# A change to a kernel

A Trainium2 kernel in Tile. Each change is traced through the code before it is run; then its result is given, and at the end why.

## The inputs

From the reference program:

~~~python
D_MODEL = 1024
BATCH = 1
SEQ = 256
DEPTH = 2
GRID_W = 64
ROPE_THETA = 10000.0
EPS = 1e-6
Q_BLOCK = 128
MLA_HEADS = 8
MLA_Q_LORA = 256
MLA_KV_LORA = 128
MLA_NOPE = 64
MLA_ROPE = 32
MLA_V = 64
MLA_QK = MLA_NOPE + MLA_ROPE
GQA_HEADS = 8
GQA_KV_HEADS = 2
GQA_HEAD_DIM = 64
POOL_WINDOWS = (2, 4, 8, 16)
POOL_GROUPS = 4
POOL_GROUP = 128
POOL_WIDTH = POOL_GROUPS * POOL_GROUP
N_BRANCH = 3
MLA_OUT = MLA_HEADS * MLA_V
GQA_OUT = GQA_HEADS * GQA_HEAD_DIM
D_FF = 2816
CONV_W = 3
IN_SIZES = (MLA_Q_LORA, MLA_KV_LORA, MLA_ROPE,
            GQA_HEADS * GQA_HEAD_DIM, GQA_KV_HEADS * GQA_HEAD_DIM, GQA_KV_HEADS * GQA_HEAD_DIM,
            POOL_WIDTH, N_BRANCH * D_MODEL)
IN_WIDTH = (MLA_Q_LORA + MLA_KV_LORA + MLA_ROPE
            + (GQA_HEADS + 2 * GQA_KV_HEADS) * GQA_HEAD_DIM
            + POOL_WIDTH + N_BRANCH * D_MODEL)
PLE_DIM = 256
HEAD_DIM = 64
DIFF_HEADS = 4
DSA_HEADS = 8
IDX_HEADS = 8
IDX_DIM = 64
TOPK_MAX = 256
N_GROUPS = 4
D_EXPERT = 256
def setup_inputs(seed=0):
    out = dict(first_inputs(seed))
    for name, value in second_inputs(seed + 1).items():
        if name != "x":
            out[name + "_2"] = value
    return out
def setup_inputs(seed=0):
    import zlib
    import numpy as np
    out = dict(_drawn_inputs(seed))
    spreads = {}
    factors = {'mla_q_norm_g': 2.944,
     'mla_q_head_g': 2.921,
     'mla_k_head_g': 2.713,
     'gqa_q_head_g': 3.018,
     'gqa_k_head_g': 2.96,
     'ffn_conv_b': 2.801,
     'diff_subln_g_2': 8.0,
     'ln1_g_2': 2.866,
     'ln1_b_2': 2.937,
     'b_route_group_2': 8.0,
     'b_route_expert_2': 8.0,
     'ln2_g_2': 3.539,
     'ln2_b_2': 3.038}
    for name, (base, spread) in spreads.items():
        noise = np.random.default_rng([zlib.crc32(name.encode()), seed]).standard_normal(out[name].shape)
        drawn = base * np.exp(spread * noise) if base else spread * noise
        out[name] = __import__('jax').numpy.asarray(drawn.astype(out[name].dtype))
    for name, factor in factors.items():
        out[name] = (out[name] * factor).astype(out[name].dtype)
    return out
~~~

## The kernel

This version passes the check below. Parts that the changes do not touch are left out, as marked.

~~~python
import math
from contextlib import ExitStack
import numpy as np
import concourse.bass as bass
import concourse.tile as tile
from concourse import mybir
F32 = mybir.dt.float32
F32R = mybir.dt.float32r
I32 = mybir.dt.int32
AF = mybir.ActivationFunctionType
ALU = mybir.AluOpType
AX = mybir.AxisListType
PSUM = bass.MemoryType.PSUM
P = 128
S = 256
D = 1024
DEPTH = 2
DFF = 2816
EPS = 1e-6
LN_EPS = 1e-5
NEG = -1e30
ALPHA = (2 * DEPTH) ** 0.25
CAP = 32
TOPK = 64
# ... lines 25 to 32 stand in the diff
    def __init__(self, net, xf, w_gate, c0, branches, order):
        self.net, self.xf, self.wg, self.c0, self.br, self.order = net, xf, w_gate, c0, branches, order
        self.g, self.m, self.parts = {}, [None, None], None
    def gate(self, b, cb):
        def f():
            net = self.net
            g = self.g[b, cb] = net.big([P, 4, S], name="gate")
            def done(j, ps):
                net.nc.scalar.activation(g[:, 2 * j:2 * j + 2], ps, AF.Tanh, scale=0.5)
            net.proj_feat(self.xf, self.wg, 8, self.c0 + 1024 * b + 512 * cb, done)
        return f
    def add(self, b, cb):
        def f():
            net = self.net
            nc = net.nc
            w, o = self.br[b]
            first, last = b == self.order[0], b == self.order[-1]
            if first:
                self.m[cb] = net.big([P, 4, S], name="m")
            if last and self.parts is None:
                self.parts = net.new_h()
            def done(j, ps):
                g = self.g[b, cb][:, 2 * j:2 * j + 2]
                m = self.m[cb][:, 2 * j:2 * j + 2]
                if first:
                    nc.vector.scalar_tensor_tensor(m, g, 1.0, ps, op0=ALU.add, op1=ALU.mult)
                    return
                u = net.t2([P, 2, S])
                nc.vector.scalar_tensor_tensor(u, g, 1.0, ps, op0=ALU.add, op1=ALU.mult)
                nc.gpsimd.tensor_add(m, m, u)
                if last:
                    hh, ll = (p[:, 4 * cb + 2 * j:4 * cb + 2 * j + 2] for p in self.parts)
                    nc.scalar.activation(hh, m, AF.Copy, scale=0.5)
                    nc.vector.scalar_tensor_tensor(ll, m, 0.5, hh.bitcast(F32), op0=ALU.mult, op1=ALU.subtract)
            net.proj_feat(lambda k: (o[0][:, k], o[1][:, k]), w, 4, 512 * cb, done)
        return f
class Net:
    def __init__(self, ctx, tc, ins, out, ring=6, hl=4, nb4=13, dbg=None):
# ... lines 71 to 77 stand in the diff
        self.b2 = pool("b2", 10)
        self.xp = pool("xp", 1)
        self.tp = pool("tp", 2)
        self.acc = pool("acc", 4, space=PSUM)
        self.w = pool("w", 4, space=PSUM)
        self.n = 0
        self.nsplit = 0
        self.nev = 0
        self.pts = {}
        self.n_ring, self.n_hl = ring, hl
        self.ahead = []
    def nm(self, s):
        self.n += 1
        return f"{s}_{self.n}"
    def big(self, shape, dt=F32, name="b"):
        return self.b4.tile(shape, dt, tag="b4", name=self.nm(name))
    def tmp(self, tag, shape, dt=F32, bufs=None):
        return self.tp.tile(shape, dt, tag=tag, name=self.nm(tag), **({"bufs": bufs} if bufs else {}))
    def t2(self, shape, dt=F32):
        return self.b2.tile(shape, dt, tag="b2", name=self.nm("t2"))
    def pacc(self):
        return self.acc.tile([P, 512], F32, tag="acc", name=self.nm("acc"))
    def pw(self):
        return self.w.tile([P, 512], F32, tag="w", name=self.nm("w"))
    def load_raw(self, src, shape):
        t = self.ring.tile([P, 2048], F32, tag="ring", name=self.nm("ring"))
# ... lines 104 to 112 left out
    def block(self, src):
        w, k0, nk, c0, n = src
        return self.i[w[0]][w[1]][k0 * P:(k0 + nk) * P, c0:c0 + n].rearrange("(k p) f -> p k f", p=P)
    def load_ahead(self, srcs):
        for src in srcs:
            self.ahead.append((src, self.load_raw(self.block(src), src[2::2])))
    def new_parts(self):
        t = self.hl.tile([P, 2, 1024], F32R, tag="HL", name=self.nm("HL"))
        return t[:, 0], t[:, 1]
    def unit(self, src):
# ... lines 123 to 127 left out
        for k in range(0, a, step):
            m = min(step, a - k)
            hv, lv = (t[:, :m * per].rearrange("p (a b) -> p a b", a=m) for t in self.new_parts())
            nc.scalar.copy(hv, v[:, k:k + m])
# ... lines 132 to 136 left out
    def mm3(self, out, a, b, start, stop):
        mm = self.nc.tensor.matmul
        mm(out, a[0], b[0], start=start, stop=False)
        mm(out, a[0], b[1], start=False, stop=False)
        mm(out, a[1], b[0], start=False, stop=stop)
    def proj_tok(self, xs, w, nk, c0, n, done):
        acc = [self.pacc() for _ in range(2)]
        step = min(4, nk)
        for k0 in range(0, nk, step):
            u = self.unit((w, k0, step, c0, n))
            for t in range(2):
                for k in range(step):
                    self.mm3(acc[t][:, :n], xs(k0 + k, t), u[k], k0 + k == 0, k0 + k == nk - 1)
        for t in range(2):
            done(t, acc[t])
    def proj_feat(self, x, w, nk, c0, done):
        n = 2048 // nk
        for c in range(0, 512, n):
            u = self.unit((w, 0, nk, c0 + c, n))
            for j in range(n // 256):
                ps = self.pacc()
                self.feat_pair(ps, x, u, 256 * j)
                done((c + 256 * j) // 256, ps.rearrange("p (a b) -> p a b", a=2))
    def feat_pair(self, ps, x, u, c):
        for f in range(2):
            for k in range(len(u)):
                wt = [part[:, c + f * P:c + (f + 1) * P] for part in u[k]]
                self.mm3(ps[:, f * S:(f + 1) * S], wt, x(k), k == 0, k == len(u) - 1)
    def proj_full(self, xs, srcs, nu, done):
        acc = [[self.pacc() for _ in range(2)] for _ in range(2)]
        for i in range(nu):
            self.full_step(acc, xs, srcs(i), i, nu)
        for t in range(2):
            for c in range(2):
                done(t, c, acc[t][c])
    def full_step(self, acc, xs, src, i, nu):
        u = self.unit(src)
        for t in range(2):
            for c in range(2):
                for k in range(2):
                    wt = [part[:, c * 512:(c + 1) * 512] for part in u[k]]
                    self.mm3(acc[t][c], xs(2 * i + k, t), wt, i == 0 and k == 0, i == nu - 1 and k == 1)
    def to_parts(self, hh, ll, ps, scale=None):
        nc = self.nc
        if scale is None:
            nc.scalar.copy(hh, ps)
            nc.vector.tensor_sub(ll, ps, hh.bitcast(F32))
        else:
            nc.scalar.activation(hh, ps, AF.Identity, scale=scale)
            nc.vector.scalar_tensor_tensor(ll, ps, scale, hh.bitcast(F32), op0=ALU.mult, op1=ALU.subtract)
    def new_h(self):
        h = self.xp.tile([P, 8, S], F32R, tag="hH", name=self.nm("hH"))
        lo = self.xp.tile([P, 8, S], F32R, tag="hL", name=self.nm("hL"))
        return h, lo
    def transpose_x(self, src, gcol=None):
        nc = self.nc
        hh, ll = self.new_h()
        for j in range(4):
            ps = self.pw().rearrange("p (a b) -> p a b", a=2)
            for t in range(2):
                for a in range(2):
                    c = 2 * j + a
                    nc.tensor.transpose(ps[:, a, t * P:(t + 1) * P], src(t)[:, c * P:(c + 1) * P], self.ident)
            if gcol is None:
                self.to_parts(hh[:, 2 * j:2 * j + 2], ll[:, 2 * j:2 * j + 2], ps)
            else:
                for a in range(2):
                    c = 2 * j + a
                    self.to_parts(hh[:, c], ll[:, c], ps[:, a], gcol[:, c:c + 1])
        return hh, ll
    def rms_transpose(self, gcol):
        nc = self.nc
        xn = []
        for t in range(2):
# ... lines 211 to 213 left out
            rs = self.tmp("rs", [P, 1], bufs=4)
# ... lines 215 to 219 left out
    def setup(self):
# ... lines 221 to 226 left out
        self.ident = c[:, C_ID:C_ID + P]
        self.ft = self.cp.tile([P, DEPTH, T_N], F32, name="ft")
        nc.sync.dma_start(self.ft, i["ft"].rearrange("l p n -> p l n"))
        self.ones = self.cp.tile([P, P], F32, name="ones")
# ... lines 231 to 235 left out
        self.nc.sync.dma_start(dst, bass.AP(tensor=src.tensor, offset=src.offset + start, ap=[[0, P], [1, n]]))
# ... lines 237 to 240 left out
    def softmax_T(self, lq, rk, scale, mask=None):
        nc = self.nc
        ps = self.pw()
# ... lines 244 to 247 left out
        mx = self.tmp("mx", [P, 2], bufs=4)
        nm = self.tmp("nm", [P, 2], bufs=4)
# ... lines 250 to 255 left out
        else:
            src = self.t2([P, 512])
            for t in range(2):
                sl = slice(off[t], off[t] + nk[t])
# ... lines 260 to 262 left out
        for t in range(2):
            sl = slice(off[t], off[t] + nk[t])
# ... lines 265 to 267 left out
    def normalise(self, pr, su, causal):
# ... lines 269 to 271 left out
        for t in range(2):
            sl = (slice(0, P) if t == 0 else slice(P, P + S)) if causal else slice(t * S, t * S + S)
# ... lines 274 to 276 left out
        ps = self.pw()
# ... lines 278 to 290 left out
    def rsqrt(self, dst, src, eps):
        nc = self.nc
        nc.gpsimd.tensor_scalar(dst, src, eps, None, op0=ALU.add)
        nc.gpsimd.tensor_tensor(dst, dst, self.half[:, :dst.shape[-1]], op=ALU.pow)
    def evac(self, dst, src):
        self.nev += 1
        if self.nev % 2:
            self.nc.scalar.copy(dst, src)
        else:
            self.nc.vector.tensor_copy(dst, src)
    def pair_out(self, pts, vs, causal, hh, ll):
        nc = self.nc
        ps = self.pw()
# ... lines 304 to 315 left out
        for _, n, i in order:
            seqs[n][i]()
    def first_layer(self, l):
        nc, i = self.nc, self.i
        ft = self.ft[:, l]
# ... lines 321 to 323 left out
        v3 = lambda ap, a: ap.rearrange("p (a b) -> p a b", a=a)
        def tables(cc, ss, n, g, gs):
            t1 = self.tmp(f"T1_{n}", [P, 2, n], bufs=2)
            t2 = self.tmp(f"T2_{n}", [P, 2, n], bufs=2)
# ... lines 328 to 336 left out
        hh, ll = self.rms_transpose(ft[:, T_AN:T_AN + 8])
        xs = lambda k, t: (hh[:, k, t * P:(t + 1) * P], ll[:, k, t * P:(t + 1) * P])
        xf = lambda k: (hh[:, k], ll[:, k])
        def rope(dst, src, tab, t, nh, half, bt, add):
            t1, t2 = tab
# ... lines 342 to 347 left out
        rs = self.tmp("mrs", [P, 2, 3], bufs=1)
# ... lines 349 to 380 left out
        def gqa_q(t, ps):
# ... lines 382 to 392 left out
            tr = self.pw()
# ... lines 394 to 396 left out
        def gqa_kv(t, ps):
# ... lines 398 to 408 left out
            tr = self.pw()
# ... lines 410 to 418 left out
        def head_T(dst, src, t):
            tr = self.pw()
# ... lines 421 to 447 left out
        def up(w, nk, k0, n, fn):
# ... lines 449 to 458 left out
        wp = self.t2([P, 4, P])
        nc.sync.dma_start(wp, i["pool_w"][l].rearrange("g c d -> c g d"))
        def pool_branch():
            po.extend(self.big([P, 4, S], F32R, "po") for _ in range(2))
            pa = self.big([P, 4, 272], name="pa")
            pb = self.big([P, 4, 272], name="pb")
# ... lines 465 to 467 left out
            def done(j, ps):
                self.evac(pa[:, 2 * j:2 * j + 2, 8:264], ps)
            self.proj_feat(xf, w_in, 8, 1184, done)
            add = nc.gpsimd.tensor_add
# ... lines 472 to 527 left out
    def residual(self, mh, ml, w, alpha):
        nc = self.nc
        def done(t, cb, ps):
            xv = self.x[:, t, cb * 512:(cb + 1) * 512]
            if alpha is None:
                nc.vector.tensor_add(xv, xv, ps)
            else:
                nc.vector.scalar_tensor_tensor(xv, xv, alpha, ps, op0=ALU.mult, op1=ALU.add)
        self.proj_full(lambda k, t: (mh[:, k, t * P:(t + 1) * P], ml[:, k, t * P:(t + 1) * P]),
                       lambda u: (w, 2 * u, 2, 0, D), 4, done)
    def ffn(self, l):
        nc, i = self.nc, self.i
        ft = self.ft[:, l]
        hh, ll = self.rms_transpose(ft[:, T_FN:T_FN + 8])
# ... lines 542 to 544 left out
        acc = [[self.pacc() for _ in range(2)] for _ in range(2)]
        parts = {}
        def up(j):
# ... lines 548 to 568 left out
        def down(j):
# ... lines 570 to 577 left out
        for t in range(2):
            for cb in range(2):
                xv = self.x[:, t, cb * 512:(cb + 1) * 512]
                nc.vector.tensor_add(xv, xv, acc[t][cb])
    def dump(self, name, l, t):
        key = f"{name}{l}"
        if key in self.dbg:
            self.nc.sync.dma_start(self.dbg[key], t.bitcast(F32) if t.dtype == F32R else t)
# ... lines 586 to 612 left out
    def second_layer(self, l):
# ... lines 614 to 619 left out
        v3 = lambda ap, a: ap.rearrange("p (a b) -> p a b", a=a)
        hh, ll = self.transpose_x(lambda t: self.x[:, t])
# ... lines 622 to 629 left out
        nc.vector.reduce_sum(lam, prod, axis=AX.X)
# ... lines 631 to 647 left out
        def idx_a(t, ps):
            rope(iq[t][:, :5], v3(ps[:, :320], 5), t, 5)
        def idx_b(t, ps):
            rope(iq[t][:, 5:9], v3(ps[:, :256], 4), t, 4)
            nc.gpsimd.tensor_copy(iq[t][:, 9], iq[t][:, 8])
            nc.vector.tensor_scalar(iw[:, t], ps[:, 256:264], 0.125 * 8 ** -0.5, None, op0=ALU.mult)
            tr, tk = self.pw(), self.pw()
            q = iq[t].rearrange("p h d -> p (h d)")
            for j in range(4):
                nc.tensor.transpose(tr[:, j * P:(j + 1) * P], q[:, j * P:(j + 1) * P], self.ident)
            nc.tensor.transpose(tk[:, :P], q[:, 512:640], self.ident)
            self.evac(iqT[:, :, t * P:(t + 1) * P], v3(tr, 4))
            self.evac(ikT[:, t * P:(t + 1) * P], tk[:, :P])
        mb = self.t2([P, 3 * P])
        score = self.t2([P, 3 * P])
        sls = (slice(0, P), slice(P, 3 * P))
        def idx_scores(t):
            def f():
                n = P * (t + 1)
                sc = score[:, sls[t]]
                for j in range(4):
                    b, hs = 64 * (j % 2), (2 * (j // 2), 2 * (j // 2) + 1)
                    ps = self.pw()[:, :2 * n]
                    for m, h in enumerate(hs):
                        nc.tensor.matmul(ps[:, m * n:(m + 1) * n], iqT[b:b + 64, h, t * P:(t + 1) * P],
                                         ikT[b:b + 64, :n], start=True, stop=True)
                    r = self.t2([P, 512])[:, :2 * n]
                    nc.scalar.activation(r, ps, AF.Relu)
                    for m, h in enumerate(hs):
                        nc.vector.scalar_tensor_tensor(sc, r[:, m * n:(m + 1) * n],
                                                       iw[:, t, 2 * h + j % 2:2 * h + j % 2 + 1],
                                                       cm[:, sls[t]] if j + m == 0 else sc, op0=ALU.mult, op1=ALU.add)
            return f
        def topk(t):
            def f():
                sc, m = score[:, sls[t]], mb[:, sls[t]]
                for n in range(TOPK // 8):
                    m8 = self.tmp("m8", [P, 8], bufs=2)
                    nc.vector.max(m8, sc)
                    nc.vector.match_replace(out=sc, in_to_replace=m8, in_values=sc, imm_value=-3e38)
                nc.vector.tensor_scalar(m, sc, -2e38, NEG, op0=ALU.is_gt, op1=ALU.mult)
# ... lines 689 to 692 left out
        def heads_T(name, c0):
            dst = self.big([P, 4, S], name=name)
            def done(t, ps):
                q = self.t2([P, 8, 64])
                rope(q, v3(ps, 8), t, 8)
                q = q.rearrange("p h d -> p (h d)")
                tr = self.pw()
                for j in range(4):
                    nc.tensor.transpose(tr[:, j * P:(j + 1) * P], q[:, j * P:(j + 1) * P], self.ident)
                self.evac(dst[:, :, t * P:(t + 1) * P], v3(tr, 4))
            self.proj_tok(xs, w_in, 8, c0, 512, done)
            return dst
        def values(name, c0):
            dst = self.big([P, 2, 512], name=name)
            self.proj_tok(xs, w_in, 8, c0, 512, lambda t, ps: self.evac(dst[:, t], ps))
            return dst
        T = {}
        late = lambda fn, name, c0: lambda: T.__setitem__(name, fn(name, c0))
# ... lines 711 to 717 left out
        def alloc(parts, name):
            return lambda: parts.extend(self.big([P, 4, S], F32R, name) for _ in range(2))
        def diff_head(h):
            def f():
                pr, su = [], []
                for b in range(2):
                    p_, s_ = self.softmax_T(lambda t: T["dq"][64 * b:64 * b + 64, h, t * P:(t + 1) * P],
                                            lambda n: T["dk"][64 * b:64 * b + 64, h, :n], 0.125, cm)
                    pr.append(p_)
                    su.append(s_)
                r = self.tmp("r", [P, 2], bufs=4)
                nc.vector.reciprocal(r, su[1])
                nc.vector.scalar_tensor_tensor(r, su[0], nlam, r, op0=ALU.mult, op1=ALU.mult)
                for t in range(2):
                    nc.vector.scalar_tensor_tensor(pr[0][:, sls[t]], pr[1][:, sls[t]], r[:, t:t + 1], pr[0][:, sls[t]],
                                                   op0=ALU.mult, op1=ALU.add)
                pt = self.probs_T(pr[0], True)
                ps = self.pw()
# ... lines 736 to 740 left out
                rs = self.tmp("drs", [P, 2], bufs=2)
                o = self.t2([P, S])
# ... lines 743 to 745 left out
                nc.vector.scalar_tensor_tensor(rs, su[0], 128 * LN_EPS, su[0], op0=ALU.mult, op1=ALU.mult)
                nc.vector.tensor_add(ss, ss, rs)
                nc.gpsimd.tensor_tensor(rs, ss, self.half[:, :2], op=ALU.pow)
                for t in range(2):
                    nc.vector.tensor_scalar(o[:, t * P:(t + 1) * P], ps[:, t * P:(t + 1) * P], rs[:, t:t + 1], None,
                                            op0=ALU.mult)
                tr = self.pw()
                for t in range(2):
                    nc.tensor.transpose(tr[:, t * P:(t + 1) * P], o[:, t * P:(t + 1) * P], self.ident)
                self.to_parts(ya[0][:, h], ya[1][:, h], tr[:, :S], gsub)
# ... lines 756 to 763 left out
                if h % 2:
                    self.pair_out(self.pts, [lambda k, n=n: T["sv"][:, k, 64 * n:64 * n + 64] for n in (h - 1, h)],
                                  True, yb[0][:, j], yb[1][:, j])
            return f
        mg = Merge(self, xf, w_in, 3656, [(("w_branch_diff_2", l), ya), (("w_branch_dsa_2", l), yb)], (0, 1))
        self.weave([alloc(ya, "ya")] + [diff_head(h) for h in range(4)] + [topk(1)],
                   [late(heads_T, "sq", 1536), late(heads_T, "sk", 2048), late(values, "sv", 2560), mg.gate(0, 0)])
        self.weave([alloc(yb, "yb")] + [dsa_head(h) for h in range(8)],
                   [mg.gate(0, 1), mg.add(0, 0), mg.add(0, 1), mg.gate(1, 0), mg.gate(1, 1)])
        mg.add(1, 0)()
# ... lines 774 to 820 stand in the diff
        for t in range(2):
            ps = self.pw()
            for k in range(8):
                nc.tensor.matmul(ps[:, :64], xr[k // 4][:, k % 4, t * P:(t + 1) * P], wr[:, k], start=k == 0,
                                 stop=k == 7)
            nc.vector.tensor_add(g8[:, t, :4], ps[:, :4], rows[:, R_BR:R_BR + 4])
            nc.vector.tensor_add(le[:, t].rearrange("p a b -> p (a b)"), ps[:, 4:36], rows[:, R_BR + 4:R_BR + 36])
        pick = self.tmp("pick", [P, 2, 2, 8], bufs=1)
        nc.gpsimd.memset(pick, 3e38)
        t8 = lambda name: self.tmp(name, [P, 2, 8], bufs=1)
        m8, wk, e8, el, sel, w2 = (t8(n) for n in ("rm8", "rwk", "re8", "rel", "rsel", "rw2"))
        oh = self.tmp("roh", [P, 2, 4], bufs=1)
        sm, den = (self.tmp(n, [P, 2], bufs=1) for n in ("rsm", "rden"))
        pr4 = self.tmp("rp4", [P, 2, 4, 8], bufs=1)
        nmx = self.tmp("rnm", [P, 2, 1], bufs=1)
        def top(src, n, which):
            for t in range(2):
                nc.vector.max(m8[:, t], src[:, t])
            nc.vector.tensor_copy(pick[:, which, :, :n], m8[:, :, :n])
# ... lines 840 to 846 stand in the diff
            nc.scalar.activation(e8[:, t, :4], g8[:, t, :4], AF.Exp, bias=nmx[:, t], accum_out=sm[:, t:t + 1])
        nc.vector.tensor_mul(pr4, le, oh[:, :, :, None].to_broadcast([P, 2, 4, 8]))
# ... lines 849 to 1035 stand in the diff
_LN = ["ln1_g_2", "ln1_b_2", "ln2_g_2", "ln2_b_2"]
def _constants():
    f = np.float32
    c = np.zeros((P, C_N), f)
    p = np.arange(P)
    c[:, C_ID:C_ID + P] = np.eye(P)
    tri = np.where(p[None, :] <= p[:, None], 0.0, NEG).astype(f)
    c[:, C_CM:C_CM + P] = tri
    c[:, C_CM + 2 * P:C_CM + 3 * P] = tri
    c[:, C_TRI:C_TRI + P] = p[:, None] < p[None, :]
    c[:, C_IOTA:C_IOTA + 32] = np.arange(32)
    c[:, C_THR:C_THR + 7] = CAP * np.arange(1, 8)
    t = np.arange(S)
    for cc, cs, rot in ((C_CCM, C_SSM, 32), (C_CCG, C_SSG, 64)):
# ... lines 1050 to 1053 left out
        lay = lambda a: a.reshape(2, P, rot).transpose(1, 0, 2).reshape(P, 2 * rot)
        c[:, cc:cc + 2 * rot] = lay(np.concatenate([co, co], -1))
        c[:, cs:cs + 2 * rot] = lay(np.concatenate([-si, si], -1))
    inv = (f(1.0) / f(500000.0) ** (np.arange(0, 16, 2, dtype=f) / f(16))).astype(f)
    c[:, C_INVF:C_INVF + 16] = np.concatenate([inv, inv])
    for g, w in enumerate((2, 4, 8, 16)):
        n = np.clip(t + w - w // 2, 0, S) - np.clip(t - w // 2, 0, S)
        e = (f(w) / n.astype(f)).astype(f)
        c[:, C_EDGE + 16 * g:C_EDGE + 16 * g + 16] = np.concatenate([e[:8], e[-8:]])[None]
    return c
def _arrays(inputs):
    a = {n: np.ascontiguousarray(inputs[n]) for n in _WEIGHTS + _LN}
    g = {n: np.asarray(v) for n, v in inputs.items()}
    L = DEPTH
    cols = lambda v: v.reshape(L, -1, P).transpose(0, 2, 1)
# ... lines 1069 to 1075 stand in the diff
        [qh, kh, swap(qh[:, 64:]), swap(kh[:, 64:]), gq, gk, swap(gq), swap(gk),
         g["diff_lambda_2"].reshape(L, 256), g["b_route_group_2"], g["b_route_expert_2"]], -1)
    a["wr"] = np.concatenate([g["w_route_group_2"], g["w_route_expert_2"],
                              np.zeros((L, D, 28), g["w_route_group_2"].dtype)], -1)
    a["pT"] = g["p_2"][:, 0].transpose(0, 2, 1)
    a["pos"] = g["positions_2"][0].reshape(2, P).T
    a["const"] = _constants()
    return {n: np.ascontiguousarray(v) for n, v in a.items()}
def program(tc, ins, out, dbg=None):
    with ExitStack() as ctx:
# ... lines 1086 to 1092 left out
def kernel(**inputs):
# ... lines 1094 to 1099 left out
    out = nc.dram_tensor("out_x", (1, S, D), F32, kind="ExternalOutput").ap()
# ... lines 1101 to 1104 left out
~~~

## The check

Each version is built for the chip and then run in the instruction-level simulator with its race detector on. The run must end, and the outputs must be finite and agree with the reference within bounds. A version can fail by a data race, a semaphore race, a deadlock, NaN or inf, wrong values, a read of memory that it has not written, or a refusal by the build. The simulator fills memory that was never written with NaN and refuses most reads of bytes that still belong to an earlier tile. Tile gives a tile its slot at its first write; tiles of one tag take their slots in the order in which the code first writes them, while other ready work may be reordered; a deadlock over slots is found when the kernel is built.

## Change 1, to the kernel above

~~~diff
--- before.py
+++ after.py
@@ -25,8 +25,8 @@
 C_ID, C_CM, C_TRI, C_IOTA, C_THR = 0, 128, 512, 640, 672
 C_CCM, C_SSM, C_CCG, C_SSG, C_INVF, C_EDGE = 680, 744, 808, 936, 1064, 1080
 C_N = 1144
-T_AN, T_FN, T_PS, T_CW, T_CB, T_QN, T_KVN, T_SUB = 0, 8, 16, 20, 152, 196, 198, 199
-T_N = 200
+T_AN, T_FN, T_PS, T_CW, T_CB, T_QN, T_KVN, T_SUB, T_LG, T_LB = 0, 8, 16, 20, 152, 196, 198, 199, 200, 208
+T_N = 216
 R_QH, R_KH, R_QHS, R_KHS, R_GQ, R_GK, R_GQS, R_GKS, R_LAM, R_BR = 0, 96, 192, 224, 256, 320, 384, 448, 512, 768
 R_N = 804
 class Merge:
@@ -71,7 +71,6 @@
         self.tc, self.nc, self.i, self.out, self.dbg = tc, tc.nc, ins, out, dbg or {}
         pool = lambda name, bufs, **k: ctx.enter_context(tc.tile_pool(name=name, bufs=bufs, **k))
         self.cp = pool("cp", 1)
-        self.dram = pool("kept", 1, space=bass.MemoryType.DRAM)
         self.ring = pool("ring", ring)
         self.hl = pool("hl", hl)
         self.b4 = pool("b4", nb4)
@@ -774,47 +773,53 @@
         mg.add(1, 1)()
         self.residual(*mg.parts, ("w_out_2", l), ALPHA)
         self.dump("sr", l, self.x)
-        self.layer_norm(*self.norm_rows(l, "ln1"))
-        self.dump("s1", l, self.x)
         nxt = [(("w_in_2", l + 1), k0, 4, c0, n) for c0, n in ((3072, 320), (3392, 264), (0, 512)) for k0 in (0, 4)]
         ln = self.experts(l, rows, lambda: self.load_ahead(nxt) if l + 1 < DEPTH else None)
         self.layer_norm(*ln)
     def norm_rows(self, l, name):
-        if name == "ln1":
-            g, b = self.big([P, D], name="lng"), self.big([P, D], name="lnb")
-        else:
-            g, b = (self.xp.tile([P, D], F32, tag=t, name=self.nm("ln")) for t in ("hH", "hL"))
+        g, b = self.big([P, D], name="lng"), self.big([P, D], name="lnb")
         self.bcast_row(g, self.i[f"{name}_g_2"], l * D, D)
         self.bcast_row(b, self.i[f"{name}_b_2"], l * D, D)
         return g, b
+    def moments(self, t):
+        nc = self.nc
+        st = self.tmp("st", [P, 2, 6], bufs=2)
+        mv = self.tmp("mv", [P, 2], bufs=2)
+        rs = self.tmp("lrs", [P, 1], bufs=2)
+        for n in range(2):
+            nc.vector.bn_stats(st[:, n], self.x[:, t, n * 512:(n + 1) * 512])
+        nc.vector.bn_aggr(mv, st.rearrange("p a b -> p (a b)"))
+        self.rsqrt(rs, mv[:, 1:2], LN_EPS)
+        return mv[:, 0:1], rs
     def layer_norm(self, g, b):
         nc = self.nc
         for t in range(2):
             x = self.x[:, t]
-            st = self.tmp("st", [P, 2, 6], bufs=2)
-            mv = self.tmp("mv", [P, 2], bufs=2)
-            rs = self.tmp("lrs", [P, 1], bufs=2)
-            for n in range(2):
-                nc.vector.bn_stats(st[:, n], x[:, n * 512:(n + 1) * 512])
-            nc.vector.bn_aggr(mv, st.rearrange("p a b -> p (a b)"))
-            self.rsqrt(rs, mv[:, 1:2], LN_EPS)
-            nc.vector.scalar_tensor_tensor(x, x, mv[:, 0:1], g, op0=ALU.subtract, op1=ALU.mult)
+            mu, rs = self.moments(t)
+            nc.vector.scalar_tensor_tensor(x, x, mu, g, op0=ALU.subtract, op1=ALU.mult)
             nc.vector.scalar_tensor_tensor(x, x, rs, b, op0=ALU.mult, op1=ALU.add)
     def experts(self, l, rows, ahead):
         nc, i = self.nc, self.i
         c = self.c
         v3 = lambda ap, a: ap.rearrange("p (a b) -> p a b", a=a)
+        ft = self.ft[:, l]
+        gain = lambda k: (ft[:, T_LG + k:T_LG + k + 1], ft[:, T_LB + k:T_LB + k + 1])
         wr = self.t2([P, 8, 64])
-        nc.sync.dma_start(wr, i["wr"][l].rearrange("(k p) f -> p k f", p=P))
-        x = self.x
+        nc.sync.dma_start(wr, i["wr"][l].rearrange("(p c) f -> p c f", p=P))
+        g1, b1 = self.norm_rows(l, "ln1")
+        z = [self.big([P, 8, P], name="z") for _ in range(2)]
+        for t in range(2):
+            mu, rs = self.moments(t)
+            nc.vector.tensor_scalar(z[t], self.x[:, t].rearrange("q (p c) -> q c p", c=8), mu, rs, op0=ALU.subtract,
+                                    op1=ALU.mult)
         xr = [self.big([P, 4, S], name="xr") for _ in range(2)]
         for j in range(4):
             ps = self.pw()
-            for t in range(2):
-                for a in range(2):
-                    k = 2 * j + a
-                    nc.tensor.transpose(ps[:, a * S + t * P:a * S + (t + 1) * P], x[:, t, k * P:(k + 1) * P], self.ident)
-            self.evac(xr[j // 2][:, 2 * (j % 2):2 * (j % 2) + 2], v3(ps, 2))
+            for a in range(2):
+                for t in range(2):
+                    nc.tensor.transpose(ps[:, a * S + t * P:a * S + (t + 1) * P], z[t][:, 2 * j + a], self.ident)
+            for a in range(2):
+                self.affine(xr[j // 2][:, 2 * (j % 2) + a], ps[:, a * S:(a + 1) * S], *gain(2 * j + a))
         g8 = self.tmp("g8", [P, 2, 8], bufs=1)
         le = self.tmp("le", [P, 2, 4, 8], bufs=1)
         nc.gpsimd.memset(g8, NEG)
@@ -840,7 +845,7 @@
             for t in range(2):
                 nc.vector.match_replace(out=wk[:, t], in_to_replace=pick[:, which, t], in_values=src[:, t],
                                         imm_value=-3e38)
-            nc.vector.tensor_scalar(nmx, m8[:, :, :1], -1.0, None, op0=ALU.mult)
+            nc.gpsimd.tensor_scalar(nmx, m8[:, :, :1], -1.0, None, op0=ALU.mult)
         top(g8, 1, 0)
         nc.vector.tensor_scalar(oh, wk[:, :, :4], -2e38, None, op0=ALU.is_lt)
         for t in range(2):
@@ -849,187 +854,184 @@
         nc.vector.reduce_sum(el, pr4.rearrange("p t g e -> p t e g"), axis=AX.X)
         top(el, 2, 1)
         nc.vector.tensor_scalar(sel, wk, -2e38, None, op0=ALU.is_lt)
-        for t in range(2):
-            nc.scalar.activation(e8[:, t], el[:, t], AF.Exp, bias=nmx[:, t])
-        nc.vector.tensor_mul(w2, sel, e8)
-        nc.vector.reduce_sum(den, w2, axis=AX.X)
-        nc.vector.tensor_mul(den, den, sm)
-        nc.vector.reciprocal(den, den)
-        nc.vector.tensor_mul(w2, w2, den[:, :, None].to_broadcast([P, 2, 8]))
-        comb = self.tmp("comb", [P, 2, 32], bufs=1)
         mask = self.tmp("mask", [P, 2, 32], bufs=1)
         for t in range(2):
-            ohb = oh[:, t, :, None].to_broadcast([P, 4, 8])
-            nc.vector.tensor_mul(v3(mask[:, t], 4), ohb, sel[:, t, None, :].to_broadcast([P, 4, 8]))
-            nc.gpsimd.tensor_mul(v3(comb[:, t], 4), ohb, w2[:, t, None, :].to_broadcast([P, 4, 8]))
+            nc.vector.tensor_mul(v3(mask[:, t], 4), oh[:, t, :, None].to_broadcast([P, 4, 8]),
+                                 sel[:, t, None, :].to_broadcast([P, 4, 8]))
         ps = self.pw()
         mm = mask.rearrange("p t e -> p (t e)")
         nc.tensor.matmul(ps[:, :64], c[:, C_TRI:C_TRI + P], mm, start=True, stop=True)
         nc.tensor.matmul(ps[:, 64:128], self.ones, mm, start=True, stop=True)
-        cnt = self.tmp("cnt", [P, 4, 32], bufs=1)
-        nc.vector.tensor_copy(cnt, v3(ps[:, :128], 4))
         place = self.tmp("place", [P, 2, 32], bufs=1)
+        cnt = self.tmp("cnt", [P, 2, 32], bufs=1)
         nc.vector.tensor_scalar(place, mask, -1e4, 1e4, op0=ALU.mult, op1=ALU.add)
-        nc.vector.tensor_add(place, place, cnt[:, :2])
-        nc.vector.tensor_add(place[:, 1], place[:, 1], cnt[:, 2])
-        nc.gpsimd.tensor_add(cnt[:, 2], cnt[:, 2], cnt[:, 3])
+        nc.vector.tensor_add(place, place, v3(ps[:, :64], 2))
+        nc.vector.tensor_copy(cnt, v3(ps[:, 64:128], 2))
+        nc.vector.tensor_add(place[:, 1], place[:, 1], cnt[:, 0])
+        oneh = self.one_hots(place)
+        comb = self.tmp("comb", [P, 2, 32], bufs=1)
+        for t in range(2):
+            nc.scalar.activation(e8[:, t], el[:, t], AF.Exp, bias=nmx[:, t])
+        nc.gpsimd.tensor_mul(w2, sel, e8)
+        nc.vector.reduce_sum(den, w2, axis=AX.X)
+        nc.vector.tensor_mul(den, den, sm)
+        nc.vector.reciprocal(den, den)
+        nc.gpsimd.tensor_mul(w2, w2, den[:, :, None].to_broadcast([P, 2, 8]))
+        for t in range(2):
+            nc.gpsimd.tensor_mul(v3(comb[:, t], 4), oh[:, t, :, None].to_broadcast([P, 4, 8]),
+                                 w2[:, t, None, :].to_broadcast([P, 4, 8]))
+        nc.gpsimd.tensor_add(cnt[:, 0], cnt[:, 0], cnt[:, 1])
         mx = self.tmp("emx", [P, 1], bufs=1)
-        nc.vector.reduce_max(mx, cnt[:, 2], axis=AX.X)
+        nc.vector.reduce_max(mx, cnt[:, 0], axis=AX.X)
         over = self.tmp("over", [P, 7], bufs=1)
         nc.vector.tensor_scalar(over, c[:, C_THR:C_THR + 7], mx, None, op0=ALU.is_lt)
         nc.vector.reduce_sum(mx, over, axis=AX.X)
         more = self.tmp("more", [P, 1], I32, bufs=1)
         nc.vector.tensor_copy(more, mx)
-        kept = self.dram.tile([P, 2, D], F32, tag="kept", name=self.nm("kept"))
-        nc.sync.dma_start(kept, x)
-        xg, st, cs = self.slots(self.token_parts(x), place, comb)
-        self.embed(l, xr)
-        self.expert_pass(l, xg, st, cs)
+        for t in range(2):
+            x = self.x[:, t]
+            nc.vector.scalar_tensor_tensor(v3(x, P), z[t].rearrange("q c p -> q p c"), ALPHA, v3(g1, P), op0=ALU.mult,
+                                           op1=ALU.mult)
+            nc.vector.scalar_tensor_tensor(x, b1, ALPHA, x, op0=ALU.mult, op1=ALU.add)
+        slot = 0
+        def weights(src):
+            nonlocal slot
+            n = slot % (self.n_ring + self.n_hl + 2) - self.n_ring
+            slot += 1
+            if n < 0:
+                t = self.ring.tile([P, 2, D], F32, tag="ring", name=self.nm("we"))
+            elif n < self.n_hl:
+                t = self.hl.tile([P, 2, D], F32, tag="HL", name=self.nm("we"))
+            else:
+                t = self.xp.tile([P, 2, D], F32, tag=("hH", "hL")[n - self.n_hl], name=self.nm("we"))
+            nc.sync.dma_start(t, src)
+            return t
+        def spare(src):
+            t = self.hl.tile([P, 2, D], F32, tag="HL", name=self.nm("we"))
+            nc.sync.dma_start(t, src)
+            return t
+        self.expert_pass(l, z, oneh, comb, gain, weights, self.embed(l, xr, weights))
         ln = self.norm_rows(l, "ln2")
         ahead()
         n = nc.values_load(more[0:1, 0:1], min_val=0, max_val=7)
         with self.tc.If(n > 0):
             with self.tc.For_i(0, n, 1):
                 nc.vector.tensor_scalar(place, place, -float(CAP), None, op0=ALU.add)
-                again = self.hl.tile([P, 2, D], F32, tag="HL", name=self.nm("again"))
-                nc.sync.dma_start(again, kept)
-                xg, st, cs = self.slots(self.token_parts(again), place, comb)
-                self.expert_pass(l, xg, st, cs, spare=True)
+                self.expert_pass(l, z, self.one_hots(place), comb, gain, spare)
         return ln
-    def token_parts(self, x):
-        nc = self.nc
-        xe = []
-        for t in range(2):
-            h, lo = (v.rearrange("q (c p) -> q c p", c=8) for v in self.new_parts())
-            src = x[:, t].rearrange("q (p c) -> q c p", c=8)
-            nc.scalar.copy(h, src)
-            nc.vector.tensor_sub(lo, src, h.bitcast(F32))
-            xe.append((h, lo))
-        return xe
-    def slots(self, xe, place, comb):
-        nc = self.nc
-        c = self.c
-        oneh, sw = [], []
-        for t in range(2):
-            s = self.big([P, 32, CAP], F32R, "oneh")
-            nc.vector.tensor_tensor(s, c[:, None, C_IOTA:C_IOTA + CAP].to_broadcast([P, 32, CAP]),
-                                    place[:, t, :, None].to_broadcast([P, 32, CAP]), op=ALU.is_equal)
-            oneh.append(s.rearrange("p e c -> p (e c)"))
-            w = self.big([P, 32, CAP], name="sw")
-            nc.gpsimd.tensor_mul(w, s.bitcast(F32), comb[:, t, :, None].to_broadcast([P, 32, CAP]))
-            sw.append(w.rearrange("p e c -> p (e c)"))
-        xg = []
-        for k in range(8):
-            g = self.big([P, 32 * CAP], name="xg")
-            for hf in range(2):
+    def affine(self, dst, src, scale, offset):
+        self.nev += 1
+        if self.nev % 2:
+            self.nc.scalar.activation(dst, src, AF.Identity, scale=scale, bias=offset)
+        else:
+            self.nc.vector.tensor_scalar(dst, src, scale, offset, op0=ALU.mult, op1=ALU.add)
+    def one_hots(self, place):
+        out = []
+        for t in range(2):
+            s = self.big([P, 32, CAP], name="oneh")
+            self.nc.vector.tensor_tensor(s, self.c[:, None, C_IOTA:C_IOTA + CAP].to_broadcast([P, 32, CAP]),
+                                         place[:, t, :, None].to_broadcast([P, 32, CAP]), op=ALU.is_equal)
+            out.append(s)
+        return out
+    def expert_pass(self, l, z, oneh, comb, gain, weights, after_first=None):
+        nc = self.nc
+        mm = nc.tensor.matmul
+        flat = lambda ap: ap.rearrange("p a b -> p (a b)")
+        def gather(pair):
+            out = []
+            for j in range(4):
+                if j % 2 == 0:
+                    out.append(self.big([P, 4, S], name="xg"))
                 ps = self.pw()
-                for t in range(2):
-                    for j in range(2):
-                        nc.tensor.matmul(ps, xe[t][j][:, k], oneh[t][:, hf * 512:(hf + 1) * 512], start=t + j == 0,
-                                         stop=t + j == 2)
-                self.evac(g[:, hf * 512:(hf + 1) * 512], ps)
-            xg.append(g)
-        st = []
-        for j in range(2):
-            s = self.big([P, 4, S], F32R, "st")
-            for a in range(2):
-                ps = self.pw()
-                for b in range(2):
-                    g = 4 * j + 2 * a + b
+                for a in range(2):
+                    k = 2 * j + a
                     for t in range(2):
-                        nc.tensor.transpose(ps[:, b * S + t * P:b * S + (t + 1) * P],
-                                            oneh[t][:, g * P:(g + 1) * P].bitcast(F32), self.ident)
-                self.evac(s[:, 2 * a:2 * a + 2], ps.rearrange("p (a b) -> p a b", a=2))
-            st.append(s)
-        cs = self.tmp("cs", [P, 8], bufs=2)
-        ps = self.pw()
-        for g in range(8):
-            for t in range(2):
-                nc.tensor.matmul(ps[:, g:g + 1], sw[t][:, g * P:(g + 1) * P], self.ones[:, :1], start=t == 0,
-                                 stop=t == 1)
-        nc.vector.tensor_copy(cs, ps[:, :8])
-        return xg, st, cs
-    def expert_loads(self, l, spare):
-        i = self.i
-        n = 0
-        def raw(w, e):
-            nonlocal n
-            ring = not spare and n % (self.n_ring + self.n_hl) < self.n_ring
-            p, tag = (self.ring, "ring") if ring else (self.hl, "HL")
-            n += 1
-            t = p.tile([P, 2048], F32, tag=tag, name=self.nm("we"))
-            self.nc.sync.dma_start(t, w[l, e // 8, e % 8].rearrange("(p c) f -> p (c f)", p=P))
-            return t
-        for g in range(8):
-            for w in ("gate", "up", "down"):
-                for e in range(4):
-                    yield raw(i[f"w_exp_{w}_2"], 4 * g + e)
-    def expert_pass(self, l, xg, st, cs, spare=False):
-        nc = self.nc
-        loads = self.expert_loads(l, spare)
-        mm = nc.tensor.matmul
+                        mm(ps[:, a * S:(a + 1) * S], z[t][:, k], flat(oneh[t])[:, pair * S:(pair + 1) * S],
+                           start=t == 0, stop=t == 1)
+                for a in range(2):
+                    self.affine(out[-1][:, 2 * (j % 2) + a], ps[:, a * S:(a + 1) * S], *gain(2 * j + a))
+            return out
+        xg = gather(0)
+        sw = []
+        for t in range(2):
+            s = self.big([P, 32, CAP], name="sw")
+            nc.gpsimd.tensor_mul(s, oneh[t], comb[:, t, :, None].to_broadcast([P, 32, CAP]))
+            sw.append(flat(s))
+        if after_first is not None:
+            after_first()
+        src = lambda w, e: self.i[f"w_exp_{w}_2"][l, e // 8, e % 8].rearrange("(p c) f -> p (c f)", p=P)
+        nxt = None
         for g in range(8):
             ps = self.pacc()
-            for m in range(2):
-                wt = [next(loads) for _ in range(4)]
+            h0 = (g % 2) * P
+            for m, w in enumerate(("gate", "up")):
+                wt = [flat(weights(src(w, 4 * g + e).rearrange("p (a b) -> p a b", a=2))) for e in range(4)]
                 for k in range(8):
                     for e in range(4):
-                        q = slice(32 * e, 32 * e + 32)
-                        mm(ps[q, m * S:(m + 1) * S], xg[k][:, g * P + 32 * e:g * P + 32 * e + 32], wt[e][:, k * S:(k + 1) * S],
+                        mm(ps[32 * e:32 * e + 32, m * S:(m + 1) * S],
+                           xg[k // 4][:, k % 4, h0 + 32 * e:h0 + 32 * e + 32], wt[e][:, k * S:(k + 1) * S],
                            start=k == 0, stop=k == 7, tile_position=(0, 32 * e))
             sil = self.t2([P, S])
             hid = self.t2([P, 2, P])
             nc.scalar.activation(sil, ps[:, :S], AF.Silu)
-            nc.vector.scalar_tensor_tensor(hid, sil.rearrange("s (p c) -> s c p", c=2), cs[:, g:g + 1],
-                                           ps[:, S:].rearrange("s (p c) -> s c p", c=2), op0=ALU.mult, op1=ALU.mult)
+            nc.vector.tensor_mul(hid, sil.rearrange("s (p c) -> s c p", c=2),
+                                 ps[:, S:].rearrange("s (p c) -> s c p", c=2))
             tr = self.pw()
             for j in range(2):
                 nc.tensor.transpose(tr[:, j * P:(j + 1) * P], hid[:, j], self.ident)
-            hT = self.t2([P, S])
-            self.evac(hT, tr[:, :S])
-            wd = [next(loads) for _ in range(4)]
-            yh, yl = self.big([P, D], F32R, "yh"), self.big([P, D], F32R, "yl")
+            for t in range(2):
+                nc.tensor.transpose(tr[:, S + t * P:S + (t + 1) * P], sw[t][:, g * P:(g + 1) * P], self.ident)
+            hs = self.t2([P, 512])
+            self.evac(hs, tr)
+            wd = [weights(src("down", 4 * g + e).rearrange("p (a b) -> p a b", a=2)) for e in range(4)]
+            y = self.big([P, D], name="y")
             for n in range(2):
                 pd = self.pacc()
+                sl = slice(n * 512, (n + 1) * 512)
                 for j in range(2):
                     for e in range(4):
-                        q = slice(32 * e, 32 * e + 32)
-                        mm(pd[q], hT[:, j * P + 32 * e:j * P + 32 * e + 32], wd[e][:, j * D + n * 512:j * D + (n + 1) * 512],
+                        mm(pd[32 * e:32 * e + 32], hs[:, j * P + 32 * e:j * P + 32 * e + 32], wd[e][:, j, sl],
                            start=j == 0, stop=j == 1, tile_position=(0, 32 * e))
-                sl = slice(n * 512, (n + 1) * 512)
-                self.to_parts(yh[:, sl], yl[:, sl], pd)
+                self.evac(y[:, sl], pd)
+            if g % 2 == 0 and g < 6:
+                nxt = gather(g // 2 + 1)
+            elif g % 2:
+                xg = nxt
             for t in range(2):
                 for n in range(2):
                     sl = slice(n * 512, (n + 1) * 512)
                     pb = self.pw()
-                    sg = st[g // 4][:, g % 4, t * P:(t + 1) * P]
-                    mm(pb, sg, yh[:, sl], start=True, stop=False)
-                    mm(pb, sg, yl[:, sl], start=False, stop=True)
+                    mm(pb, hs[:, S + t * P:S + (t + 1) * P], y[:, sl], start=True, stop=True)
                     nc.vector.tensor_add(self.x[:, t, sl], self.x[:, t, sl], pb)
-    def embed(self, l, xr):
+    def embed(self, l, xr, weights):
         nc, i = self.nc, self.i
-        hh, ll = self.new_h()
-        for j in range(2):
-            sl = slice(4 * j, 4 * j + 4)
-            nc.scalar.copy(hh[:, sl], xr[j])
-            nc.vector.tensor_sub(ll[:, sl], xr[j], hh[:, sl].bitcast(F32))
-        p0, ph, pl = self.t2([P, 2, S]), self.t2([P, 2, S], F32R), self.t2([P, 2, S], F32R)
-        nc.sync.dma_start(p0, i["pT"][l].rearrange("(k p) t -> p k t", p=P))
-        nc.scalar.copy(ph, p0)
-        nc.vector.tensor_sub(pl, p0, ph.bitcast(F32))
-        tg = [self.big([P, D], name="tg") for _ in range(2)]
-        def gate(t, n, ps):
-            v = tg[t][:, n * 512:(n + 1) * 512]
-            nc.scalar.activation(v, ps, AF.Tanh, scale=0.5)
-            nc.gpsimd.tensor_scalar(v, v, 0.5, 0.5, op0=ALU.mult, op1=ALU.add)
-        def done(t, n, ps):
-            sl = slice(n * 512, (n + 1) * 512)
-            v, xv = tg[t][:, sl], self.x[:, t, sl]
-            nc.vector.tensor_mul(v, v, ps)
-            nc.vector.scalar_tensor_tensor(xv, xv, ALPHA, v, op0=ALU.mult, op1=ALU.add)
-        tok = lambda a, b: lambda k, t: (a[:, k, t * P:(t + 1) * P], b[:, k, t * P:(t + 1) * P])
-        self.proj_full(tok(hh, ll), lambda u: (("w_ple_gate_2", l), 2 * u, 2, 0, D), 4, gate)
-        self.proj_full(tok(ph, pl), lambda u: (("w_ple_2", l), 0, 2, 0, D), 1, done)
+        pT = self.t2([P, 2, S])
+        nc.sync.dma_start(pT, i["pT"][l].rearrange("(p c) t -> p c t", p=P))
+        wg = [weights(i["w_ple_gate_2"][l].rearrange("(p c) f -> p c f", p=P)[:, 2 * n:2 * n + 2]) for n in range(4)]
+        wp = weights(i["w_ple_2"][l].rearrange("(p c) f -> p c f", p=P))
+        def products():
+            tg = [self.big([P, D], name="tg") for _ in range(2)]
+            def product(lhs, ws, done):
+                acc = [[self.pacc() for _ in range(2)] for _ in range(2)]
+                for k in range(2 * len(ws)):
+                    for t in range(2):
+                        for n in range(2):
+                            nc.tensor.matmul(acc[t][n], lhs(k)[:, t * P:(t + 1) * P],
+                                             ws[k // 2][:, k % 2, n * 512:(n + 1) * 512], start=k == 0,
+                                             stop=k == 2 * len(ws) - 1)
+                for t in range(2):
+                    for n in range(2):
+                        sl = slice(n * 512, (n + 1) * 512)
+                        done(tg[t][:, sl], self.x[:, t, sl], acc[t][n])
+            def gate(v, x, ps):
+                nc.scalar.activation(v, ps, AF.Tanh, scale=0.5)
+                nc.gpsimd.tensor_scalar(v, v, 0.5, 0.5, op0=ALU.mult, op1=ALU.add)
+            def add(v, x, ps):
+                nc.vector.tensor_mul(v, v, ps)
+                nc.gpsimd.tensor_add(x, x, v)
+            product(lambda k: xr[k // 4][:, k % 4], wg, gate)
+            product(lambda k: pT[:, k], [wp], add)
+        return products
 _WEIGHTS = ["x", "w_in", "mla_w_uq", "mla_w_ukv", "pool_w", "w_branch_mla", "w_branch_gqa", "w_branch_pool", "w_out",
             "ffn_w_up", "ffn_w_down", "w_in_2", "w_branch_diff_2", "w_branch_dsa_2", "w_out_2", "w_exp_gate_2",
             "w_exp_up_2", "w_exp_down_2", "w_ple_2", "w_ple_gate_2"]
@@ -1069,7 +1071,8 @@
     a["ft"] = np.concatenate(
         [cols(g["attn_norm_g"]), cols(g["ffn_norm_g"]), cols(g["pool_scale"]),
          cols(g["ffn_conv_w"].reshape(L, -1)), cols(g["ffn_conv_b"]), cols(g["mla_q_norm_g"]),
-         cols(g["mla_kv_norm_g"]), cols(g["diff_subln_g_2"])], -1)
+         cols(g["mla_kv_norm_g"]), cols(g["diff_subln_g_2"]),
+         g["ln1_g_2"].reshape(L, P, 8), g["ln1_b_2"].reshape(L, P, 8)], -1)
     swap = lambda v: np.concatenate([v[:, v.shape[1] // 2:], v[:, :v.shape[1] // 2]], -1)
     qh, kh, gq, gk = g["mla_q_head_g"], g["mla_k_head_g"], g["gqa_q_head_g"], g["gqa_k_head_g"]
     a["rows"] = np.concatenate(
~~~

### Trace

1. Hunks in order.
 - Constants: `T_LG, T_LB = 200, 208`, `T_N = 216`.
 - `Net.__init__`: the DRAM pool goes.
 - `second_layer`: the ln1 `layer_norm` and its dump go. `norm_rows` takes two `b4` tiles. `moments` is split out.
 - `experts`: new `z` (2 `b4` tiles); `xr` comes from `z` through `affine`; `wr` is laid out `(p c)`.
 - Router: `nmx` moves to gpsimd; `cnt` becomes [P,2,32]; the expert exps come after the one-hots; `x` is rewritten from `z`, `g1`, `b1`; `weights` rotates over ring, HL, hH and hL.
 - `expert_pass`: F32 gathers in pairs, `sw` transposed into `hs`, one `y`.
 - `embed`: splits into loads and `products`.
 - `_arrays`: ft gains two blocks of 8.

2. Table widths. The old ft blocks are 8+8+4+132+44+2+1+1 = 200, so ln1_g lands at 200..207 and ln1_b at 208..215. The tile grows by 2·16·4 = 128 bytes per partition, while `cnt` loses 256 and `cs` goes. Space does not grow.

3. Does the feature order match? `z[t]` is `"q (p c) -> q c p"`, so z[q,c,p] is feature 8p+c. The transpose of `z[t][:, k]` puts p on partitions. `reshape(L, P, 8)` gives column k = g[8p+k], and `gain(k)` reads that column. `wr`, `w_ple_gate_2` and the expert gate and up weights all use `(p c)` with c=8, and `wg[k // 2][:, k % 2]` selects c=k. `pT` and `w_ple_2` both use c=2. All agree.

4. Is `x` right after ln1 is folded? `z` = (x−mu)·rs. Then x = ALPHA·z·g1 followed by b1·ALPHA + x, which is ALPHA·LN(x). The old embed applied ALPHA at its add; the new `add` ends in a plain `tensor_add(x, x, v)`. ALPHA enters once. `v3(x, P)` is [P,128,8], matching `"q c p -> q p c"`. Both `moments` and `z` read raw x earlier in the code, so the overwrite is a WAR that Tile orders.

5. Router. `place` adds `ps[:, :64]`, the prefix within each token half. `cnt` copies the totals from `ps[:, 64:128]`; `place[:, 1]` adds `cnt[:, 0]` before gpsimd turns `cnt[:, 0]` into the sum. This matches the old cnt[:,2] and cnt[:,3]. Is `nmx` stale for the later exp? The first exp into `e8[:, t, :4]` uses the group value, `top(el, 2, 1)` rewrites `nmx`, and the second exp reads that. `sm` is kept from the first. Correct.

6. Gather. For pair 0, columns 0..255 of the one-hot are experts 0..7; g=0 uses h0=0 and g=1 uses h0=128. At g=0 `nxt = gather(1)`, at g=1 `xg = nxt`; at g=6 no gather; at g=7 xg becomes a stale nxt that is never read. Pairs 0..3 are gathered at start, g=0, 2 and 4. An empty slot now holds the offset instead of 0. Does that leak? Its column of `sw` is zero, and the final matmul uses `hs[:, S + t * P...]`, the transposed `sw`; y there is finite, so it contributes 0.

7. Combination weights. The old code multiplied hid by `cs`; now `sw` = oneh·comb carries the weight in the last product. It is applied once. `tr` is filled in columns 0..255 by hid and 256..511 by `sw`, so `evac(hs, tr)` reads only written data.

8. PSUM. In `gather` the half a=1 starts a group in the bank of a=0 after that group has ended; per the Trainium skill's page on PSUM, `first_mm` clears bits and not data, so half 0 stays. Then `affine` reads the two halves on ScalarE and VectorE alternately, in one bank. Can they collide? Such reads raise an error unsynchronised, but Tile's bank tracker serialises a same-bank pair of engines within a tensor. `products` uses four separate acc banks, two rounds; round two waits on the tanh reads. The column-tiled matmuls keep one bank across quadrants as before.

9. b4 slots, 13 by default. g1, b1, z×2, xr×2, oneh×2 = 8; g1 and b1 end with the x rewrite, which is issued before `expert_pass`. Then z2+xr2+oneh2+xg2+sw2+tg2 = 12. With y0, 13; nxt follows after `products` has freed xr and tg. In steady state z2+oneh2+sw2+xg2+y1+nxt2 = 11.

10. Slots in the overflow loop: z2+ln2+oneh2+sw2+xg2 = 10, y0 = 11, nxt = 13. Does y1 find a slot? y0's readers are the four `pb` matmuls of g=0, issued before y1's write and needing no b4 slot. The pass-one oneh and sw are released by then. At g=2 the old xg is gone. It fits exactly.

11. Weight slots. With ring 6 and HL 4 the cycle is 12. Embed takes ring 0..4; gate of g=0 takes ring 5 and HL 0..2; up takes HL 3, hH, hL and ring again (call 12). That last waits for `wg[0]`, whose reader is in `products`, earlier on PE than the gate matmuls. The down loads take calls 13..16, freed likewise. hH and hL last held `mg.parts`, read by `residual` before. The last of 5+96 = 101 loads is consumed in g=7. In the loop `spare` has four HL slots: up waits on the gate matmuls, down on up. There is no cycle.

12. Shapes: every `weights` tile is [P,2,1024]. Gate's flat [P,2048] is sliced `k*S`; down's row 2p+j is `wd[e][:, j, sl]`, matching hid's `"s (p c) -> s c p"`. All matmul operands are F32 on both sides, outputs 512 columns or fewer.

13. New engine operands: gpsimd `tensor_scalar` on m8, `tensor_mul` on w2 and `sw`, and `tensor_add` on x touch SBUF only. `scalar_tensor_tensor` over z and g1 has both in SBUF from partition 0. The ScalarE `Identity` takes scale and bias as [P,1] columns, legal for an ACTIVATE. VectorE's two pointer scalars are both F32.

14. Removed waits: the DRAM copy `kept` and its reload are gone; the loop now reads `z`, a live tile until the loop ends. The printed code has no other use of `self.dram`. Lines left out cannot be checked.

15. Forecast: no fault found. The riskiest access is the paired `affine` reads of one PSUM bank, closed by Tile's same-bank ordering; next the exact fit of 13 slots in the loop, closed by the `pb` matmuls that release y. The version is expected to pass.

Verdict before the run: it passes the check (chance of passing: 86 in 100).

### Result

The version deadlocked.

~~~text
DeadlockException: Deadlock detected!
Tile oneh_1851_12282 (needed by I-12268, BassTileConditionalBlock from kernel.py::917) is waiting for a slot of tag 'b4' of pool 'b4' (bufs=13); only 4 of that tag's slots are held (by lnb_1844_12239, lng_1843_12238, z_1569_10828, z_1570_10829), but this control-flow block can't start until as many are free as its body uses.
Tile ring_2147_13861 (needed by I-13862, InstDMACopy from kernel.py::104) is waiting for a slot of tag 'ring' of pool 'ring' (bufs=6); all of that tag's slots are held by ring_1845_12242, ring_1846_12244, ring_1847_12246, ring_1848_12248, ring_1849_12250, ring_1850_12252.
If the tiles on a line above must be live at the same time, raise bufs= for their tag or give some of them another tag.
  line 1104, in kernel: with tile.TileContext(nc) as tc:
~~~

## Trying a fix

The first line says that the conditional block cannot start: four of the 13 `b4` slots are held, by the second-norm rows `lng`, `lnb` and both `z` tiles. Nine are free, so the body must need more. One pass in strict order peaks at nine: `oneh`, `sw`, `xg`, `nxt` in pairs and `y`; a fresh slot for the next `y` already exceeds that. Both rows are read after the block, so they cannot yield. The change moved them from `hH`/`hL` into `b4` and added `z`. The ring line likely follows: six slots hold read-ahead blocks consumed behind the block. A repair must leave `b4` clear across the block; trimming only the rows trusts an unprinted body count. `hH` can carry both rows and `hL` both `z` halves, once `hL` leaves the weight rotation.

~~~diff
--- before.py
+++ after.py
@@ -778,5 +778,9 @@
         self.layer_norm(*ln)
     def norm_rows(self, l, name):
-        g, b = self.big([P, D], name="lng"), self.big([P, D], name="lnb")
+        if name == "ln1":
+            g, b = self.big([P, D], name="lng"), self.big([P, D], name="lnb")
+        else:
+            gb = self.xp.tile([P, 2, D], F32, tag="hH", name=self.nm("ln"))
+            g, b = gb[:, 0], gb[:, 1]
         self.bcast_row(g, self.i[f"{name}_g_2"], l * D, D)
         self.bcast_row(b, self.i[f"{name}_b_2"], l * D, D)
@@ -808,5 +812,6 @@
         nc.sync.dma_start(wr, i["wr"][l].rearrange("(p c) f -> p c f", p=P))
         g1, b1 = self.norm_rows(l, "ln1")
-        z = [self.big([P, 8, P], name="z") for _ in range(2)]
+        zt = self.xp.tile([P, 2, D], F32, tag="hL", name=self.nm("z"))
+        z = [v3(zt[:, t], 8) for t in range(2)]
         for t in range(2):
             mu, rs = self.moments(t)
@@ -897,5 +902,5 @@
         def weights(src):
             nonlocal slot
-            n = slot % (self.n_ring + self.n_hl + 2) - self.n_ring
+            n = slot % (self.n_ring + self.n_hl + 1) - self.n_ring
             slot += 1
             if n < 0:
@@ -904,5 +909,5 @@
                 t = self.hl.tile([P, 2, D], F32, tag="HL", name=self.nm("we"))
             else:
-                t = self.xp.tile([P, 2, D], F32, tag=("hH", "hL")[n - self.n_hl], name=self.nm("we"))
+                t = self.xp.tile([P, 2, D], F32, tag="hH", name=self.nm("we"))
             nc.sync.dma_start(t, src)
             return t
~~~

No `b4` tile then spans the block, so all 13 slots can become free for its body. The `[P, 2, D]` tiles match the size already used in `hH` and `hL`, so space does not grow. The weight cycle falls to 11; each reused slot waits for matmuls earlier in the code. `z` waits for `mg.parts`, already consumed by `residual`. The remaining risk is a value or race fault that the build failure hid. Chance of passing: 82 in 100.

The patched version passed the check.

The run confirms that the block can start once `b4` is clear across it; the patched version was not run on a chip. It cures the deadlock and gives up `hL` as a weight slot. "A repair must leave `b4` clear" goes too far: the message asks only that as many slots be free as the body uses. Moving the rows alone would leave 11 free, so the `z` move is not proven necessary.

## Why change 1 failed

As the message puts it, this control-flow block can't start until as many of the tag's slots are free as its body uses. Nine were too few, so the body counts as at least 10; how it is counted is not printed. Before the change, ln2 lay in `hH`/`hL`, and `again` reloaded x from the DRAM copy `kept`, so neither rows nor activations held `b4` across the block.

On a chip. The build stops while the instructions are being ordered, so no program exists and nothing reaches a chip.

The trace in hindsight. Step 10 reached the right place and went wrong: "z2+ln2+oneh2+sw2+xg2 = 10, y0 = 11, nxt = 13 ... It fits exactly." It assumed that each `y` and `xg` would be released in written order while the block ran, with slots handed out one at a time. The block instead demands its body's whole need before it starts. The printed code showed the warning: four `b4` tiles live across `with self.tc.If(n > 0):`, with no slack left. Step 15 named this fit as a risk but treated the `pb` matmuls as closing it.

The ring line does not count against step 11: the body takes only HL for weights. The patch leaves `ahead()` and its six ring blocks as they were and passes, so that line followed from the block that could not start.

To carry over. When a change puts tiles that live across a `tc.If` or `For_i` block, moved or new, into a tag the body also uses, subtract every such holder that the body itself does not use from `bufs` and require the body's full need to fit in the rest before it starts; a fit counted by releases in written order does not show that the block can start.
